# A change to a kernel

A Trainium2 kernel in raw Bass. Each change is traced through the code before it is run; then its result is given, and at the end why.

## The inputs

From the reference program:

~~~python
D_MODEL = 1024
BATCH = 1
SEQ = 256
DEPTH = 1
CHUNK = 64
ATT_HEADS = 8
HEAD_DIM = 64
ATT_WIDTH = ATT_HEADS * HEAD_DIM
LRU_WIDTH = D_MODEL - ATT_WIDTH
LRU_BLOCKS = 8
LRU_BLOCK_DIM = LRU_WIDTH // LRU_BLOCKS
CONV_WIDTH = 4
LRU_C = 8.0
Q_BLOCK = 128
N_GROUPS = 4
EXPERTS_PER_GROUP = 8
TOP_K_INNER = 2
D_EXPERT = 256
RMS_EPS = 1e-6
IN_SIZES = (ATT_WIDTH, ATT_WIDTH, ATT_WIDTH, ATT_HEADS, LRU_WIDTH, LRU_WIDTH)
IN_COLS = sum(IN_SIZES)
DEPTH_2 = 4
N_MIXERS = 3
D_FF = 2816
NORM_EPS = 1e-6
HALF_STEP = 0.5
ML_HEADS = 4
ML_DQK = D_MODEL // 8
ML_DV = D_MODEL // 4
ML_CHUNK = 64
ML_CONV = 4
ML_GATE_CAP = 15.0
ML_IN = 2 * ML_HEADS * ML_DQK + 2 * ML_HEADS * ML_DV + 2 * ML_HEADS
RW_HEAD = 64
RW_HEADS = D_MODEL // RW_HEAD
RW_LORA_W = 64
RW_LORA_A = 64
RW_LORA_G = 128
RW_LN_EPS = 64e-5
RT_HEADS = 4
RT_DK = D_MODEL // RT_HEADS
RT_DV = 2 * RT_DK
RT_CHUNK = 128
RT_ROPE_BASE = 10000.0
RT_IN = 2 * RT_HEADS * RT_DK + 2 * RT_HEADS * RT_DV
F32 = jnp.float32
def setup_inputs(seed=0):
    out = dict(first_inputs(seed))
    for name, value in second_inputs(seed + 1).items():
        if name != "x":
            out[name + "_2"] = value
    return out
def setup_inputs(seed=0):
    import zlib
    import numpy as np
    out = dict(_drawn_inputs(seed))
    spreads = {}
    factors = {'b_a': 8.0, 'b_x': 4.278, 'b_group': 2.821}
    for name, (base, spread) in spreads.items():
        noise = np.random.default_rng([zlib.crc32(name.encode()), seed]).standard_normal(out[name].shape)
        drawn = base * np.exp(spread * noise) if base else spread * noise
        out[name] = jnp.asarray(drawn.astype(out[name].dtype))
    for name, factor in factors.items():
        out[name] = (out[name] * factor).astype(out[name].dtype)
    return out
~~~

## The kernel

This version passes the check below. Parts that the changes do not touch are left out, as marked.

~~~python
from contextlib import ExitStack
import concourse.bass as bass
import numpy as np
from concourse import mybir
F32, F32R, I32 = mybir.dt.float32, mybir.dt.float32r, mybir.dt.int32
ACT, ALU = mybir.ActivationFunctionType, mybir.AluOpType
AX = mybir.AxisListType.X
P, T, D = 128, 256, 1024
KT, TT = D // P, T // P
RING, BANKS = 3, 4
PW = 256
EPS = 1e-6
# ... lines 13 to 22 left out
RW_HEADS, RW_N, RW_CHUNK = 16, 64, 64
# ... lines 24 to 80 left out
        self.norms = 0
# ... lines 82 to 88 left out
        self.hi = 0
        self.hidden = 0
        self.end = "load"
# ... lines 92 to 97 left out
        if self.end in ("plain", "norm"):
# ... lines 99 to 104 left out
        self.end = "ready"
    def norm(self, low=True):
# ... lines 107 to 109 left out
        self.end, self.times, self.late = kind, times, [self.p - 2, self.p - 1]
# ... lines 111 to 118 left out
def block_kernel(nc, d, out, consts, decays):
    ctx = ExitStack()
    with ctx:
# ... lines 122 to 136 left out
        raw = sb("raw", [P, RING, KT * PW])
        w_hi = sb("w_hi", [P, RING, KT * PW], F32R)
        w_lo = sb("w_lo", [P, RING, KT * PW], F32R)
# ... lines 140 to 143 left out
        NARROW = 36 + 16
        narrow_hi = sb("narrow_hi", [P, KT, NARROW], F32R)
        narrow_lo = sb("narrow_lo", [P, KT, NARROW], F32R)
        bias = sb("bias", [P, NARROW])
# ... lines 148 to 170 left out
        hi_made = sem("hi_made")
        lo_made = sem("lo_made")
# ... lines 173 to 179 left out
        x_quarter = sem("x_quarter")
        x_summed_act, x_summed_dve = sem("x_summed_act"), sem("x_summed_dve")
# ... lines 182 to 184 left out
        norm_hi = sem("norm_hi")
# ... lines 186 to 214 left out
        def V(name, k, n=1):
            a = VEC[name][0] + k
            return vecs[:, a:a + n]
# ... lines 218 to 225 left out
        def col_view(slot, cols=PW, rows=P):
            return raw[0:rows, slot, 0:KT * cols].rearrange("p (k c) -> p k c", c=cols)
        def row_view(slot, rows=P, tiles=2):
            return raw[0:rows, slot, 0:tiles * D].rearrange("p (k c) -> p k c", c=D)
        def act_split(act, slot, loads, used, size=KT * PW, rows=P):
# ... lines 231 to 234 left out
        def dve_split(dve, p, slot, size=KT * PW, rows=P):
# ... lines 236 to 252 left out
        def wait_evacuated(eng, n):
            eng.wait_ge(evacuated[n % BANKS], n // BANKS + 1)
# ... lines 255 to 258 left out
        def pe_columns_T(pe, b, slot, hi=act_hi, lo=act_lo, wait=None):
# ... lines 260 to 278 left out
        def pe_columns_tok(pe, b, slot, hi=act_hi, lo=act_lo):
# ... lines 280 to 294 left out
        def pe_rows(pe, slot, k0, start, hi=mix_hi, lo=mix_lo):
# ... lines 296 to 324 left out
        def pe_project(pe, c, panels, columns, first=0, **more):
# ... lines 326 to 335 left out
        def act_cross(act, c, g=None, dst=act_hi, low=True, late=True, between=None):
            norm = c.end == "norm"
            last = norm and g is None
            def acc_sum(q):
# ... lines 340 to 345 left out
                act.activation(silu_out[:, q % 2, :], acc[q][:, :], ACT.Square,
                               scale=1.0 / (32.0 * c.times), accum_out=ssq[:, q:q + 1]).then_inc(acc_summed, 1)
# ... lines 348 to 354 left out
            def high(t):
                for j in range(KT // 2):
                    act.wait_ge(turned, 8 * c.norms + 4 * t + j + 1)
                    for m in range(2):
                        k = 2 * j + m
                        last = act.activation(dst[:, k, t * P:t * P + P], turn_place(c, t, k), ACT.Copy,
                                              scale=vecs[:, g + k:g + k + 1])
                    last.then_inc(norm_hi, 1)
# ... lines 363 to 396 left out
        def dve_cross(dve, c, g=None, low=True, late=True, between=None):
# ... lines 398 to 422 left out
            def lower(t):
                for j in range(KT // 2):
                    dve.wait_ge(norm_hi, 8 * c.norms + 4 * t + j + 1)
                    for m in range(2):
                        k, tok = 2 * j + m, slice(t * P, t * P + P)
# ... lines 428 to 467 left out
        def pool_cross(pool, c, norm=True, low=True):
# ... lines 469 to 486 left out
        def pe_turn(pe, c, t, low=True):
# ... lines 488 to 499 left out
        def pe_cross(pe, c, low=True):
# ... lines 501 to 505 left out
            def wait(k):
                if k % 2 == 0:
                    pe.wait_ge(normed, 8 * (c.lows - 1) + 4 * t + k // 2 + 1)
            return wait
        def pe_half(pe, b, slot, t, wait=None):
            for k in range(KT):
                if wait:
                    wait(k)
                w, tok = slice(k * PW, k * PW + PW), slice(t * P, t * P + P)
# ... lines 515 to 541 left out
        def sp_units(sp, c, units, gate, up, down):
            p0 = c.p
# ... lines 544 to 558 left out
        def pe_units(pe, c, units):
            p0, r0 = c.p, c.n
            def pair(p, off, u0, i, between=None):
                for j in range(2):
                    pe.wait_ge(lo_made, p + (j + 1))
                    for m in range(2):
                        r = r0 + 2 + 4 * u0 + 2 * j + m
                        pe.wait_ge(evacuated[r % BANKS], 2 * i + r // BANKS)
                        pe_wide(pe, r % BANKS, (p0 + off + j) % RING, m).then_inc(tensor_done, 1)
# ... lines 568 to 576 left out
            def down(p, off, i2, u_mod, start):
                pe.wait_ge(lo_made, p + 1)
                pe.wait_ge(hidden_ready, i2)
                pe_rows(pe, (p0 + off) % RING, 2 * u_mod, start).then_inc(tensor_done, 1)
# ... lines 581 to 595 left out
            def ready(i):
                pe.wait_ge(lo_made, p0 + tail + i)
                pe.wait_ge(hidden_ready, c.hidden + units - 1 + i)
            pe_last_rows(pe, [((p0 + tail - 1 + i) % RING, mix_hi, mix_lo, 2 * ((units + i) % 2)) for i in range(2)], ready)
        def act_units(act, c, units):
            p0, r0, e0 = c.p, c.n, c.e
# ... lines 602 to 644 left out
        def dve_units(dve, c, units):
            p0, r0, hi0, e0 = c.p, c.n, c.hi, c.e
# ... lines 647 to 665 left out
            def low(h, u):
                dve.wait_ge(hi_done, u + (hi0 + 1))
                dve.tensor_tensor(mix_lo[:, 2 * h:2 * h + 2, :].rearrange("p a b -> p (a b)"), gated[:, h, :],
                                  mix_hi[:, 2 * h:2 * h + 2, :].rearrange("p a b -> p (a b)").bitcast(F32),
                                  ALU.subtract).then_inc(hidden_ready, 1)
# ... lines 671 to 677 left out
            dve.tensor_tensor(mix_lo[:, 0:2, :].rearrange("p a b -> p (a b)"), acc[0][:, :],
                              mix_hi[:, 0:2, :].rearrange("p a b -> p (a b)").bitcast(F32),
                              ALU.subtract).then_inc(hidden_ready, 1)
# ... lines 681 to 762 left out
            def done(self, ins, key, rep=0):
                assert self.count == rep * self.size + self.at[key], (key, self.count)
                self.count += 1
                ins.then_inc(self.sem, 1)
            def wait(self, eng, key, rep=0):
                eng.wait_ge(self.sem, rep * self.size + self.at[key] + 1)
# ... lines 769 to 851 left out
        def pe_att(pe, c):
# ... lines 853 to 861 left out
            def done(last):
                last.then_inc(tensor_done, 1)
            def project(x, j):
                p = c.p + A_PAN[x, j]
                pe.wait_ge(lo_made, p + 1)
                result(x, j)
                done(pe_columns_T(pe, N[x, j] % BANKS, p % RING))
# ... lines 869 to 896 left out
            def out_rows(j):
                p = c.p + len(A_PANELS) + j
                pe.wait_ge(lo_made, p + 1)
# ... lines 900 to 944 left out
            def ready(i):
                pe.wait_ge(lo_made, c.p + 13 + i)
# ... lines 947 to 950 left out
        def act_att(act, c):
# ... lines 952 to 988 left out
            def exps(h):
# ... lines 990 to 992 left out
                for t, cols, at in ((1, T, 0), (0, P, T)):
                    last = act.activation(probs[:, h % 4, at:at + cols], acc[h % 4][:, at:at + cols], ACT.Exp,
                                          bias=neg_max[:, h, t:t + 1], accum_out=sums[:, h, t:t + 1])
# ... lines 996 to 1000 left out
            def high(pair):
                att_act.done(copy(mix_hi[:, pair, :], got("values", pair)[:, 0:T]), ("high", pair))
# ... lines 1003 to 1059 left out
        def dve_att(dve, c):
# ... lines 1061 to 1067 left out
            def ahead(x, j):
                q = c.p + A_PAN[x, j] + RING
                dve_split(dve, q, q % RING)
            def conv(pair):
                wait_evacuated(dve, N["rec", pair])
                two = (2 * pair, 2 * pair + 1)
# ... lines 1074 to 1094 left out
            def lru_out(j):
                two = slice(2 * j, 2 * j + 2)
                att_dve.done(dve.tensor_tensor(lru_r[:, two, :], lru_r[:, two, :], gate_T[:, two, :], ALU.mult), ("lru", j))
            def lru_low(j):
                att_act.wait(dve, ("lru_high", j))
                mix = slice(4 + 2 * j, 6 + 2 * j)
                att_dve.done(dve.tensor_tensor(mix_lo[:, mix, :], lru_r[:, 2 * j:2 * j + 2, :], mix_hi[:, mix, :].bitcast(F32),
                                               ALU.subtract), ("lru_low", j))
            def low(pair):
                att_act.wait(dve, ("high", pair))
                read(dve.tensor_tensor(mix_lo[:, pair, :], bank[N["values", pair] % BANKS][:, 0:T],
                                       mix_hi[:, pair, :].bitcast(F32), ALU.subtract), "values", pair)
            att_dve.done(dve.memset(rec_in[:, :, 0:3], 0.0), "padded")
            dve.wait_ge(f_high, 1)
            dve.tensor_tensor(f_lo[:, :, :], f_w[:, :, :], f_hi[:, :, :].bitcast(F32), ALU.subtract).then_inc(f_low, 1)
# ... lines 1110 to 1136 left out
            dve.tensor_tensor(narrow_lo[:, :, :], narrow[:, :, :], narrow_hi[:, :, :].bitcast(F32),
                              ALU.subtract).then_inc(narrow_low, 1)
# ... lines 1139 to 1244 left out
        def sp_moe(sp, c):
# ... lines 1246 to 1248 left out
            sp.wait_ge(lo_made, MOE_PANEL)
            sp.wait_ge(order_known, 1)
            first = [sp.value_load(g_id[0:1, r:r + 1], min_val=0, max_val=GROUPS - 1) * PER_GROUP for r in range(GROUPS)]
            for (kind, u), p in MOE_PAN.items():
                at = (p - MOE_PANEL) % RAW_RING
                if p >= MOE_PANEL + RAW_RING:
                    sp.wait_ge(lo_made, p - (RAW_RING - 1))
# ... lines 1256 to 1258 left out
        def pe_moe(pe, c):
# ... lines 1260 to 1309 left out
            def columns(kind, u):
                p = MOE_PAN[kind, u]
                slot = p % RING
                pe.wait_ge(lo_made, p + 1)
                if u < DENSE:
                    pe_columns_T(pe, N[kind, u] % BANKS, slot).then_inc(tensor_done, 1)
# ... lines 1316 to 1327 left out
            def half_rows(u, half):
                p, e, r = MOE_PAN["D", u], u % PER_GROUP, u // PER_GROUP
                slot = p % RING
                if half == 0:
                    pe.wait_ge(lo_made, p + 1)
# ... lines 1333 to 1340 left out
            def rows(u):
                p = MOE_PAN["D", u]
                pe.wait_ge(lo_made, p + 1)
# ... lines 1344 to 1386 left out
        def act_moe(act, c):
# ... lines 1388 to 1394 left out
            def split(p, used):
# ... lines 1396 to 1401 left out
                act.activation(w_hi[:, p % RING, :], moe_slab(p), ACT.Copy).then_inc(hi_made, 1)
            def ahead(kind, u):
                split(MOE_PAN[kind, u] + RING, E[kind, u])
            def gather(r, half):
                b = got("gather", r, half)
                for j in range(4):
                    k = 4 * half + j
                    last = act.activation(moe_xhi[:, r - 1, k * P:k * P + P], b[:, j * P:j * P + P], ACT.Copy,
                                          scale=vecs[:, g + k:g + k + 1])
# ... lines 1411 to 1413 left out
            act.activation(e_all[:, :, :], e_all[:, :, :], ACT.Exp).then_inc(router, 1)
# ... lines 1415 to 1469 left out
        def dve_moe(dve, c):
# ... lines 1471 to 1490 left out
            def split(p):
# ... lines 1492 to 1494 left out
                dve.wait_ge(hi_made, p + 1)
                dve.tensor_tensor(w_lo[:, p % RING, :], moe_slab(p), w_hi[:, p % RING, :].bitcast(F32),
                                  ALU.subtract).then_inc(lo_made, 1)
            def ahead(kind, u):
                split(MOE_PAN[kind, u] + RING)
# ... lines 1500 to 1526 left out
            dve.tensor_tensor(e_all[:, :, :], inner[:, :, :], over(small[:, 2, :], TT, 8),
                              ALU.subtract).then_inc(router, 1)
# ... lines 1529 to 1552 left out
                    last = dve.tensor_scalar(moe_take[:, r, t, :], C("slot"), t_slot[:, t, r + 1:r + 2],
                                             rstd[:, 2 + t:3 + t], ALU.is_equal, ALU.mult)
# ... lines 1555 to 1600 left out
            def hidden_lo(u):
                h = u % 2
                dve.wait_ge(hi_done, hi0 + u + 1)
                if u < DENSE:
                    dve.tensor_tensor(mix_lo[:, 2 * h:2 * h + 2, :].rearrange("p a b -> p (a b)"), gated[:, h, :],
                                      mix_hi[:, 2 * h:2 * h + 2, :].rearrange("p a b -> p (a b)").bitcast(F32),
                                      ALU.subtract).then_inc(hidden_ready, 1)
                else:
                    dve.tensor_tensor(mix_lo[:, 2 * h:2 * h + 2, 0:P], part[h][:, 0:2 * P].rearrange("p (a b) -> p a b", a=2),
                                      mix_hi[:, 2 * h:2 * h + 2, 0:P].bitcast(F32), ALU.subtract).then_inc(hidden_ready, 1)
            def outputs(u):
                r = u // PER_GROUP - 1
                for half in range(2):
                    cols = slice(half * 512, half * 512 + 512)
                    dve.wait_ge(out_hi, 2 * r + half + 1)
                    dve.tensor_tensor(moe_xlo[:, r, cols], outs[half][:, :], moe_xhi[:, r, cols].bitcast(F32),
                                      ALU.subtract).then_inc(out_lo, 1)
# ... lines 1618 to 1645 left out
                    last = pool.tensor_scalar(moe_slot[:, r, t, :], C("slot"), t_slot[:, t, r + 1:r + 2], None, ALU.is_equal)
# ... lines 1647 to 1697 left out
        def pe_out_panels(pe, c, panels, ready, src):
            for j in range(panels - 2):
                pe.wait_ge(lo_made, c.p + j + 1)
                ready(j)
                hi, lo, k0 = src(j)
                pe_rows(pe, (c.p + j) % RING, k0, j == 0, hi, lo).then_inc(tensor_done, 1)
            def last_ready(i):
                pe.wait_ge(lo_made, c.p + panels - 1 + i)
# ... lines 1706 to 1741 left out
        def pe_ml(pe, c, r):
# ... lines 1743 to 1747 left out
            def done(last):
                last.then_inc(tensor_done, 1)
            def project(x, j):
                p = c.p + ML_PAN[x, j]
                pe.wait_ge(lo_made, p + 1)
                result(x, j)
                done((pe_columns_tok if x == "v" else pe_columns_T)(pe, N[x, j] % BANKS, p % RING))
# ... lines 1755 to 1827 left out
        def act_ml(act, c, r):
# ... lines 1829 to 1882 left out
            for h in range(4):
                b = got("num", h)
                for t in range(TT):
                    last = act.activation(ml_qk[:, 2 * h + t, :], b[:, t * T:t * T + T], ACT.Square,
                                          scale=ml_rd[:, t, h:h + 1], accum_out=ml_ss[:, t, h:h + 1])
                ml_act.done(last, f"squares{h}", r)
            ml_pool.wait(act, "rs", r)
            for h in range(2):
                for t in range(TT):
                    last = act.activation(scratch[:, t, h * ML_DV:(h + 1) * ML_DV], acc[h][:, t * T:t * T + T], ACT.Copy,
                                          scale=ml_rs[:, t, h:h + 1])
                ml_act.done(last, f"scaled{h}", r)
            projected("o", 2)
            def high(j):
                ml_dve.wait(act, f"out{j}", r)
                ml_act.done(act.activation(mix_hi[:, 2 * j:2 * j + 2, :], ml_o[:, 2 * j:2 * j + 2, :], ACT.Copy), f"high{j}", r)
# ... lines 1899 to 1908 left out
        def dve_ml(dve, c, r):
# ... lines 1910 to 1919 left out
            def ahead(x, j):
                q = c.p + ML_PAN[x, j] + RING
                dve_split(dve, q, q % RING)
# ... lines 1923 to 1996 left out
            def low(j):
                k = slice(2 * j, 2 * j + 2)
                ml_act.wait(dve, f"high{j}", r)
                ml_dve.done(dve.tensor_tensor(mix_lo[:, k, :], ml_o[:, k, :], mix_hi[:, k, :].bitcast(F32),
                                              ALU.subtract), f"low{j}", r)
# ... lines 2002 to 2062 left out
        def pe_rt(pe, c):
# ... lines 2064 to 2068 left out
            def done(last):
                last.then_inc(tensor_done, 1)
            def project(x, j):
                p = c.p + RT_PAN[x, j]
                pe.wait_ge(lo_made, p + 1)
                result(x, j)
                done((pe_columns_tok if x == "v" else pe_columns_T)(pe, N[x, j] % BANKS, p % RING))
# ... lines 2076 to 2134 left out
        def act_rt(act, c):
# ... lines 2136 to 2159 left out
            def high(h):
                rt_dve.wait(act, f"mixed{h}")
                for i in range(2):
                    hi, lo, k = rt_out(4 * h + 2 * i)
                    act.activation(hi[:, k:k + 2, :], rt_g[:, 4 * h + 2 * i:4 * h + 2 * i + 2, :],
                                   ACT.Copy).then_inc(hi_done, 1)
# ... lines 2166 to 2196 left out
        def dve_rt(dve, c):
# ... lines 2198 to 2200 left out
            def ahead(x, j):
                q = c.p + RT_PAN[x, j] + RING
                dve_split(dve, q, q % RING)
# ... lines 2204 to 2240 left out
                dve.wait_ge(tensor_done, E["S", h])
# ... lines 2242 to 2253 left out
            def mixed(h):
                for i in range(2):
                    n = N["turn", h, i]
                    dve.wait_ge(tensor_done, E["turn", h, i])
                    wait_evacuated(dve, N["g", 2 * h + i])
                    g = rt_g[:, 4 * h + 2 * i:4 * h + 2 * i + 2, :]
                    dve.tensor_tensor(g, bank[n % BANKS][:, :].rearrange("p (m t) -> p m t", m=2), g,
                                      ALU.mult).then_inc(evacuated[n % BANKS], 1)
                wait_evacuated(dve, N["turn", h, 0])
                wait_evacuated(dve, N["turn", h, 1])
                rt_dve.done(dve.nop(), f"mixed{h}")
            def low(h):
                for i in range(2):
                    hi, lo, k = rt_out(4 * h + 2 * i)
                    dve.wait_ge(hi_done, c.hi + 2 * h + i + 1)
                    rt_dve.done(dve.tensor_tensor(lo[:, k:k + 2, :], rt_g[:, 4 * h + 2 * i:4 * h + 2 * i + 2, :],
                                                  hi[:, k:k + 2, :].bitcast(F32), ALU.subtract), f"low{2 * h + i}")
# ... lines 2271 to 2305 left out
        def pool_rt(pool, c):
# ... lines 2307 to 2311 left out
            for h in range(4):
                rt_act.wait(pool, f"squares{h}")
                two = slice(2 * h, 2 * h + 2)
# ... lines 2315 to 2319 left out
        KAPPA = float(np.exp(-0.5))
        L, CHUNKS = RW_CHUNK, T // RW_CHUNK
        (rw_s0,) = layout("rw_low", ("s0", [P, 8, T]), at=scratch_at)
        (rw_g,) = layout("rw_gate", ("g", [P, 8, T]), at=scratch_at + 8192)
        rw_h, rw_xx, rw_r, rw_k, rw_v, rw_a, rw_w, rw_tmp, rw_end, rw_norm, rw_mean, rw_var, rw_ka = layout(
# ... lines 2325 to 2333 left out
        chunked = lambda a: a[:, :, :].rearrange("p (c x) t -> p c (x t)", c=CHUNKS)
        rw_Z, rw_Y, rw_inv = chunked(rw_s0), chunked(rw_xx), chunked(rw_w)
        rw_rhs, rw_u = rw_tmp[:, 0, :], rw_tmp[:, 1, :]
        RW_MIXES = ["k", "w", "a", "g", "r", "v"]
        RW_MU = {"r": 0, "k": 1, "v": 2, "w": 3, "a": 4, "g": 5}
        RW_PANELS, RW_ODD = 18, {}
        RW_PAN = {"k": 0, "l1": 4, "l2": 5, "r": 6, "v": 10, "out": 14}
        rw_extra, rw_extra2 = sem("rw_extra_loaded"), sem("rw_extra2_loaded")
        rw_mixed, rw_mhi, rw_mlow = sem("rw_mixed"), sem("rw_mixed_high"), sem("rw_mixed_low")
# ... lines 2343 to 2350 stand in the diff
            RW_EV += [(x, ch, l) for ch in range(CHUNKS) for x in "YX" if x == "Y" or l < 5]
        for ch in range(CHUNKS):
            RW_EV += [("rhs", ch, 0), ("rhs", ch, 1)]
            RW_EV += [("u", ch, 0), ("u", ch, 1)] + [("turn", ch - 2)] * (ch >= 2)
            RW_EV += [("S", ch, 0), ("S", ch, 1)] * (ch < 3) + [("y", ch, 0), ("y", ch, 1)]
        RW_EV += [("turn", 2), ("turn", 3, 0), ("turn", 3, 1)]
# ... lines 2357 to 2363 stand in the diff
        for ch in range(CHUNKS):
            RW_DVE += [("low", ch - 3)] * (ch >= 3)
            RW_DVE += [("centre", ch - 1), ("var", ch - 1)] * (ch >= 1)
            RW_DVE += [("S", ch, 0), ("S", ch, 1)] * (ch < 3)
            RW_DVE += [("scale", ch - 1)] * (ch >= 1) + [("out", ch - 2)] * (ch >= 2)
# ... lines 2369 to 2375 stand in the diff
        rw_act = Steps("rw_act", RW_ACT)
        rw_pool = Steps("rw_pool", ["ka", "norm", "bonus"] + [("rstd", *p) for ch in range(CHUNKS) for p in RW_PARTS[ch]])
        def rw_places(c):
            return {k: c.n + j for k, j in RW_RES.items()}, {k: c.e + j for k, j in RW_DONE.items()}
        def rw_moved(c):
# ... lines 2381 to 2386 stand in the diff
            w = d["rw_w_rkv_2"][0].rearrange("i (k p) c -> i p k c", p=P)
            def project(x, i):
                for j in range(4):
                    p = c.p + RW_PAN[x] + j
                    sp_panel(sp, p, p % RING, [(col_view(p % RING), w[i, :, :, j * PW:j * PW + PW])])
            project("k", 1)
            p = c.p + RW_PAN["l1"]
            v = col_view(p % RING)
            sp.wait_ge(lo_made, p - (RING - 1))
# ... lines 2396 to 2400 left out
            sp.wait_ge(lo_made, p - (RING - 1))
# ... lines 2402 to 2410 left out
        def pe_rw(pe, c):
# ... lines 2412 to 2416 left out
            def done(last):
                last.then_inc(tensor_done, 1)
            def mix_ready(x):
                i = RW_MIXES.index(x)
                def wait(k):
# ... lines 2422 to 2430 stand in the diff
                    done(pe_columns_T(pe, N[x, j] % BANKS, p % RING, hi, lo, wait=mix_ready(x) if j == 0 else None))
            project("k")
            p = c.p + RW_PAN["l1"]
            pe.wait_ge(lo_made, p + 1)
            for x in "wag":
                b = B("l1", x)
                hi, lo = rw_set(x)
# ... lines 2438 to 2447 left out
            for t in range(TT):
                for k in range(KT):
                    last = pe.matmul(b[:, 16 * t + 2 * k:16 * t + 2 * k + 2], rw_r[:, k, t * P:t * P + P], C("head_sel"),
                                     start=True, stop=True)
            done(last)
            p = c.p + RW_PAN["l2"]
            pe.wait_ge(lo_made, p + 1)
            for i, x in enumerate("wag"):
                pe.wait_ge(rw_lora_low, i + 1)
                for j in range(4):
                    b = B("l2", x, j)
                    for m in range(2):
                        w = slice((x == "g") * D + (2 * j + m) * P, (x == "g") * D + (2 * j + m) * P + P)
# ... lines 2461 to 2466 stand in the diff
                for m in range(2):
                    for t in range(TT):
                        k = 2 * j + m
                        for par in range(2):
                            last = pe.matmul(b[64 * par:64 * par + 64, m * T + t * P:m * T + t * P + P],
# ... lines 2472 to 2478 stand in the diff
                b = B("bonus", j)
                done(pe.matmul(b[:, :], C("head_ones"), rw_s0[:, 2 * j:2 * j + 2, :].rearrange("p a t -> p (a t)"),
                               start=True, stop=True))
            def each(k0=0, k1=8):
                for k in range(k0, k1):
                    for par in range(2):
                        yield k, slice(64 * par, 64 * par + 64)
            rw_dve.wait(pe, "tilde")
            for ch in range(CHUNKS):
                tok = slice(ch * L, ch * L + L)
                for x, left, right in (("T", rw_a, rw_h), ("BT", rw_h, rw_a), ("ak", rw_k, rw_h), ("rb", rw_a, rw_r),
# ... lines 2490 to 2496 left out
            for l in range(1, 6):
                for ch in range(CHUNKS):
                    b = B("Z", ch, l)
                    rw_dve.wait(pe, ("link", ch, l))
# ... lines 2501 to 2530 left out
            def turn(*part):
                b = B("turn", *part)
                rw_dve.wait(pe, ("scale", *part))
# ... lines 2534 to 2538 left out
            for ch in range(CHUNKS):
                for half in range(2):
                    if ch == 0:
                        rw_dve.wait(pe, ("inv", 3))
                        done(parts(half, acc[half], local(rw_ak, 0), chunk_of(rw_v, 0), True, True))
                    else:
                        rw_dve.wait(pe, ("S", ch - 1, half))
# ... lines 2546 to 2549 left out
                for half in range(2):
                    b = B("u", ch, half)
                    rw_act.wait(pe, ("rhs", ch, half))
# ... lines 2553 to 2570 left out
                if ch < 3:
                    for half in range(2):
                        rw_act.wait(pe, ("rhs", ch, half))
# ... lines 2574 to 2578 left out
            pe_out_panels(pe, c, 4, lambda j: rw_dve.wait(pe, ("low", 3, j // 2)), lambda j: (mix_hi, mix_lo, 2 * j))
            c.ends("norm")
        def act_rw(act, c):
            late, p0 = c.late, c.p
            act_cross(act, c, norm_col(1, 2), rw_h, low=False, late=False)
# ... lines 2584 to 2587 left out
                return bank[N[key] % BANKS]
            def read(last, *key):
                last.then_inc(evacuated[N[key] % BANKS], 1)
            def high(x, quarters=range(4)):
                i = RW_MIXES.index(x)
                if i >= 2 and 0 in quarters:
# ... lines 2594 to 2600 stand in the diff
                    act.wait_ge(rw_extra, 32)
                elif p == RW_PAN["l2"]:
                    act.wait_ge(rw_extra2, 32)
                q = p0 + p
                act_split(act, q % RING, loads(q), used)
            def lora(i, x, rows, f):
                b = got("l1", x)
                act.wait_ge(rw_cleared, 1)
# ... lines 2609 to 2617 stand in the diff
                two = slice(2 * j, 2 * j + 2)
                act.activation(rw_k[:, two, :], b[:, :].rearrange("p (m t) -> p m t", m=2), ACT.Copy)
                for m in range(2):
                    k = 2 * j + m
                    act.activation(rw_v[:, k, :], b[:, m * T:m * T + T], ACT.Copy, scale=V("k_k", k))
                    last = act.activation(rw_r[:, k, :], b[:, m * T:m * T + T], ACT.Square, scale=V("k_k", k))
                read(last, "k", j)
                ahead(j + 3, E["k", j])
                if j == 1:
                    high("w")
            high("a")
            lora(0, "w", slice(0, 64), ACT.Tanh)
            high("g")
            lora(1, "a", slice(64, 128), ACT.Copy)
            high("r")
            lora(2, "g", slice(0, 128), ACT.Sigmoid)
            ahead(7, E["l1", "g"])
# ... lines 2635 to 2640 stand in the diff
                    for m in range(2):
# ... lines 2642 to 2673 stand in the diff
                read(act.activation(rw_v[:, 2 * j:2 * j + 2, :], b[:, :].rearrange("p (m t) -> p m t", m=2), ACT.Copy),
                     "v", j)
                ahead(13 + j, E["v", j])
            rw_dve.wait(act, "bonus")
            for ch in range(CHUNKS):
                for x, dst in (("V2", rw_v), ("K2", rw_k), ("B2", rw_a)):
                    b = got(x, ch)
                    read(act.activation(dst[:, :, ch * L:ch * L + L], b[:, :].rearrange("p (k s) -> p k s", s=L), ACT.Copy),
# ... lines 2682 to 2686 left out
            def square(*part):
                k0, k1 = rw_cols(part)
                cols = slice(k0 * L, k1 * L)
                rw_dve.wait(act, ("centre", *part))
                rw_act.done(act.activation(rw_Z[:, part[0], cols], rw_Y[:, part[0], cols], ACT.Square), ("square", *part))
            def high_out(*part):
                k0, k1 = rw_cols(part)
                rw_dve.wait(act, ("out", *part))
# ... lines 2695 to 2724 left out
        def dve_rw(dve, c):
            own, p0 = own_dve, c.p
            dve_cross(dve, c, norm_col(1, 2), low=False, late=False)
            N, E = rw_places(c)
            def got(*key):
                dve.wait_ge(tensor_done, E[key])
# ... lines 2731 to 2751 stand in the diff
            def lora(i):
                dve.wait_ge(rw_lora_high, i + 1)
                dve.tensor_tensor(rw_lora_lo[:, i, :], rw_lora[:, i, :], rw_lora_hi[:, i, :].bitcast(F32),
# ... lines 2755 to 2792 stand in the diff
                two = slice(2 * j, 2 * j + 2)
                last = dve.tensor_tensor(rw_h[:, two, :], rw_v[:, two, :], b[:, :].rearrange("p (m t) -> p m t", m=2),
# ... lines 2795 to 2800 stand in the diff
            rw_act.wait(dve, "e+")
            rw_dve.wait(dve, "kk")
            rw_dve.done(dve.tensor_tensor(rw_a[:, :, :], rw_a[:, :, :], rw_xx[:, :, :], ALU.mult), "b+")
            ahead(10)
            rw_act.wait(dve, "e-")
            kk, e = (a[:, :, :].rearrange("p k (c s) -> p k c s", s=L) for a in (rw_h, rw_w))
            for k in range(KT):
                dve.tensor_scalar(kk[:, k, :, 0:1], kk[:, k, :, 0:1], -1.0, None, ALU.mult)
                last = dve.scalar_tensor_tensor(kk[:, k, :, 1:L], kk[:, k, :, 1:L], -1.0, e[:, k, :, 0:L - 1],
# ... lines 2810 to 2812 left out
            dve.wait_ge(rw_mlow, 24)
# ... lines 2814 to 2821 left out
            rw_dve.wait(dve, "prod")
            dve.tensor_tensor(rw_k[:, :, :], rw_k[:, :, :], rw_xx[:, :, :], ALU.mult)
            rw_dve.done(dve.tensor_tensor(rw_r[:, :, :], rw_r[:, :, :], rw_w[:, :, :], ALU.mult), "tilde")
            for j in range(4):
                b = got("bonus", j)
                two = slice(2 * j, 2 * j + 2)
                wait_evacuated(dve, N["v", j])
                if j == 3:
                    wait_evacuated(dve, N["bonus", 2])
# ... lines 2831 to 2833 left out
            wait_evacuated(dve, N["bonus", 3])
# ... lines 2835 to 2838 left out
            rw_dve.wait(dve, "tilde")
# ... lines 2840 to 2843 left out
            for ch in range(CHUNKS):
                inv, yt, z = eight(rw_inv[:, ch, :]), eight(rw_Y[:, ch, :]), eight(rw_Z[:, ch, :])
                dve.wait_ge(tensor_done, E["T", ch])
# ... lines 2847 to 2853 left out
                tok = slice(ch * L, ch * L + L)
# ... lines 2855 to 2887 left out
            def var(*part):
                k0, k1 = rw_cols(part)
                rw_act.wait(dve, ("square", *part))
                rw_dve.done(dve.tensor_reduce(rw_var[:, part[0], k0:k1], eight(rw_Z[:, part[0], k0 * L:k1 * L]), AX, ALU.add),
                            ("var", *part))
            def scale(*part):
                k0, k1 = rw_cols(part)
                y = eight(rw_Y[:, part[0], k0 * L:k1 * L])
                rw_pool.wait(dve, ("rstd", *part))
                rw_dve.done(dve.tensor_tensor(y, y, spread(rw_var[:, part[0], k0:k1], k1 - k0), ALU.mult), ("scale", *part))
            def out(*part):
                k0, k1 = rw_cols(part)
                ch = part[0]
                tok = slice(ch * L, ch * L + L)
                y = eight(rw_Y[:, ch, k0 * L:k1 * L])
                b = got("turn", *part)
                rw_pool.wait(dve, "bonus")
# ... lines 2905 to 2907 left out
            def low_out(*part):
                k0, k1 = rw_cols(part)
                rw_act.wait(dve, ("high", *part))
                rw_dve.done(dve.tensor_tensor(mix_lo[:, k0:k1, part[0] * L:part[0] * L + L], eight(rw_Y[:, part[0], k0 * L:k1 * L]),
                                              mix_hi[:, k0:k1, part[0] * L:part[0] * L + L].bitcast(F32), ALU.subtract), ("low", *part))
            def state(ch, half):
                cols = slice(256 * half, 256 * half + 256)
                new, old = rw_S[:, (ch + 1) % 2, cols], rw_S[:, ch % 2, cols]
                end = rw_end[:, 4 * half:4 * half + 4, ch:ch + 1].to_broadcast([P, 4, RW_N])
                dve.wait_ge(tensor_done, E["S", ch, half])
# ... lines 2918 to 2949 left out
            dve_ahead(dve, c.p)
            dve_ahead(dve, c.p + 1)
            c.p += 4; c.e += 4
            c.ends("norm")
        def pool_rw(pool, c):
# ... lines 2955 to 2966 stand in the diff
            own_pool(last)
            for j in range(4):
                two = slice(2 * j, 2 * j + 2)
                last = pool.tensor_tensor(rw_bonus[:, two, :], rw_bonus[:, two, :], rw_g[:, two, :], ALU.mult)
            own_pool(last)
            for k in range(KT):
                last = pool.tensor_scalar(rw_g[:, k, :], rw_g[:, k, :], V("ln_g", k), None, ALU.mult)
            rw_pool.done(last, "bonus")
            for ch in range(CHUNKS):
                for part in RW_PARTS[ch]:
                    k0, k1 = rw_cols(part)
                    v = rw_var[:, ch, k0:k1]
                    rw_dve.wait(pool, ("var", *part))
# ... lines 2980 to 3074 left out
~~~

## The check

Each version is built for the chip and then run in the instruction-level simulator with its race detector on. The run must end, and the outputs must be finite and agree with the reference within bounds. A version can fail by a data race, a semaphore race, a deadlock, NaN or inf, wrong values, a read of memory that it has not written, or a refusal by the build. The simulator fills memory that was never written with NaN and refuses most reads of bytes that still belong to an earlier tile.

## Change 1, to the kernel above

~~~diff
--- before.py
+++ after.py
@@ -2343,8 +2343,8 @@
         rw_lora_high, rw_lora_low = sem("rw_lora_high"), sem("rw_lora_low")
         rw_cleared = sem("rw_cleared")
         RW_EV = [("k", j) for j in range(4)] + [("l1", x) for x in "wag"] + [("sum",)]
-        RW_EV += [("l2", x, j) for x in "wag" for j in range(4)] + [("norm", j) for j in range(4)]
-        RW_EV += [(x, j) for x in "rv" for j in range(4)] + [("bonus", j) for j in range(4)]
+        RW_EV += [("l2", x, j) for x in "wag" for j in range(4)] + [("r", 0)] + [("norm", j) for j in range(4)]
+        RW_EV += [("r", j) for j in range(1, 4)] + [("v", j) for j in range(4)] + [("bonus", j) for j in range(4)]
         RW_EV += [(x, c) for c in range(CHUNKS) for x in ("T", "BT", "ak", "rb", "rk", "V2", "K2", "B2")]
         for l in range(1, 6):
             RW_EV += [("Z", ch, l) for ch in range(CHUNKS)]
@@ -2357,7 +2357,7 @@
         RW_DONE = {k: j + 1 for j, k in enumerate(RW_EV)}
         RW_RES = {k: j for j, k in enumerate(k for k in RW_EV if k[0] not in ("T", "rhs", "S"))}
         RW_PARTS = {ch: [(ch,)] if ch < 3 else [(3, 0), (3, 1)] for ch in range(CHUNKS)}
-        RW_DVE = ["xx", "kprime", "kk", "b+", "a-", "prod", "tilde", "bonus"] + [("link", ch, 1) for ch in range(CHUNKS)]
+        RW_DVE = ["xx"] + [("kprime", j) for j in range(4)] + ["kk", "b+", "a-", "prod", "tilde", "bonus"] + [("link", ch, 1) for ch in range(CHUNKS)]
         for l in range(2, 6):
             RW_DVE += [("link", ch, l) for ch in range(CHUNKS)]
         RW_DVE += [("inv", ch) for ch in range(CHUNKS)]
@@ -2369,7 +2369,7 @@
         RW_DVE += [("centre", 3, 0), ("centre", 3, 1), ("low", 1), ("var", 3, 0), ("var", 3, 1), ("out", 2)]
         RW_DVE += [("scale", 3, 0), ("scale", 3, 1), ("low", 2), ("out", 3, 0), ("low", 3, 0), ("out", 3, 1), ("low", 3, 1)]
         rw_dve = Steps("rw_dve", RW_DVE)
-        RW_ACT = ["m", "e+", "end", "e-"]
+        RW_ACT = [("m", j) for j in range(4)] + ["e+", "end", "e-"]
         for ch in range(CHUNKS):
             RW_ACT += [("rhs", ch, 0), ("rhs", ch, 1)] + [("square", ch - 1)] * (ch >= 1) + [("high", ch - 2)] * (ch >= 2)
         RW_ACT += [("square", 3, 0), ("square", 3, 1), ("high", 2), ("high", 3, 0), ("high", 3, 1)]
@@ -2381,6 +2381,8 @@
             c.p += 14; c.n += len(RW_RES); c.e += len(RW_EV)
         def rw_set(x):
             return (mix_hi, mix_lo) if RW_MIXES.index(x) % 2 else (act_hi, act_lo)
+        def rw_mix(x):
+            return rw_s0 if x in "wgv" else rw_a
         def rw_cols(part):
             return (0, 8) if len(part) == 1 else (4 * part[1], 4 * part[1] + 4)
         def sp_rw(sp, c):
@@ -2422,9 +2424,9 @@
                     if k % 2 == 0:
                         pe.wait_ge(rw_mlow, 4 * i + k // 2 + 1)
                 return wait
-            def project(x):
+            def project(x, panels=range(4)):
                 hi, lo = rw_set(x)
-                for j in range(4):
+                for j in panels:
                     p = c.p + RW_PAN[x] + j
                     pe.wait_ge(lo_made, p + 1)
                     B(x, j)
@@ -2461,6 +2463,7 @@
                         last = split_product(pe, b[:, m * T:m * T + T], w_hi[:, p % RING, w], w_lo[:, p % RING, w],
                                              rw_lora_hi[:, i, :], rw_lora_lo[:, i, :], True, True)
                     done(last)
+            project("r", [0])
             rw_pool.wait(pe, "norm")
             for j in range(4):
                 b = B("norm", j)
@@ -2472,7 +2475,7 @@
                                              rw_norm[:, t, 2 * k + par:2 * k + par + 1].to_broadcast([P, RW_N]), ident,
                                              start=True, stop=True)
                 done(last)
-            project("r")
+            project("r", range(1, 4))
             project("v")
             rw_dve.wait(pe, "prod")
             for j in range(4):
@@ -2594,7 +2597,7 @@
                     act.wait_ge(tensor_done, E[{"a": ("k", 3), "g": ("l1", "w"), "r": ("l1", "a"), "v": ("l1", "g")}[x]])
                 for q in quarters:
                     act.wait_ge(rw_mixed, 4 * i + q + 1)
-                    act.activation(rw_set(x)[0][:, 2 * q:2 * q + 2, :], rw_s0[:, 2 * q:2 * q + 2, :],
+                    act.activation(rw_set(x)[0][:, 2 * q:2 * q + 2, :], rw_mix(x)[:, 2 * q:2 * q + 2, :],
                                    ACT.Copy).then_inc(rw_mhi, 1)
             def ahead(p, used):
                 if p == RW_PAN["l1"]:
@@ -2609,9 +2612,8 @@
                 read(act.activation(rw_lora[rows, i, :], b[rows, 0:T], f), "l1", x)
                 wait_evacuated(act, N["l1", x])
                 act.activation(rw_lora_hi[:, i, :], rw_lora[:, i, :], ACT.Copy).then_inc(rw_lora_high, 1)
-            high("k", (0, 1))
+            high("k")
             ahead(1, e0)
-            high("k", (2, 3))
             ahead(2, e0)
             for j in range(4):
                 b = got("k", j)
@@ -2635,6 +2637,7 @@
             b = got("sum")
             read(act.activation(rw_norm[:, :, :].rearrange("p t h -> p (t h)"), b[:, 0:32], ACT.Copy), "sum")
             act.wait_ge(rw_lora_low, 3)
+            act.wait_ge(rw_mlow, 20)
             for x, dst, v in (("w", rw_w, "w0"), ("a", rw_a, "a0")):
                 for j in range(4):
                     b = got("l2", x, j)
@@ -2642,32 +2645,42 @@
                         k = 2 * j + m
                         last = act.activation(dst[:, k, :], b[:, m * T:m * T + T], ACT.Sigmoid, bias=V(v, k))
                     read(last, "l2", x, j)
-            rw_pool.wait(act, "ka")
-            for j in range(4):
-                wait_evacuated(act, N["l2", "a", j])
-                for k in (2 * j, 2 * j + 1):
-                    last = act.activation(rw_r[:, k, :], rw_a[:, k, :], ACT.Identity, scale=V("k_a", k),
-                                          bias=rw_ka[:, k:k + 1])
-            rw_act.done(last, "m")
             for j in range(4):
                 b = got("l2", "g", j)
                 read(act.activation(rw_g[:, 2 * j:2 * j + 2, :], b[:, :].rearrange("p (m t) -> p m t", m=2), ACT.Copy),
                      "l2", "g", j)
-            ahead(8, E["l2", "g", 3])
-            rw_dve.wait(act, "kprime")
-            for j in range(4):
+            def blend(j):
+                if j >= 2:
+                    rw_dve.wait(act, ("kprime", j - 2))
+                else:
+                    rw_pool.wait(act, "ka")
+                wait_evacuated(act, N["l2", "a", j])
+                for m in range(2):
+                    k = 2 * j + m
+                    last = act.activation(rw_tmp[:, j % 2, m * T:m * T + T], rw_a[:, k, :], ACT.Identity, scale=V("k_a", k),
+                                          bias=rw_ka[:, k:k + 1])
+                rw_act.done(last, ("m", j))
+            def r_copy(j):
                 b = got("r", j)
                 read(act.activation(rw_r[:, 2 * j:2 * j + 2, :], b[:, :].rearrange("p (m t) -> p m t", m=2), ACT.Copy),
                      "r", j)
-                ahead(9 + j, E["r", j])
-                if j == 0:
-                    high("v")
-                    rw_dve.wait(act, "xx")
-                    rw_act.done(act.activation(rw_xx[:, :, :], rw_w[:, :, :], ACT.Exp, scale=KAPPA), "e+")
-                elif j == 1:
-                    rw_act.done(act.activation(rw_end[:, :, :], rw_w[:, :, L - 1::L], ACT.Exp, scale=-KAPPA), "end")
-                    rw_act.wait(act, "end")
-                    rw_act.done(act.activation(rw_w[:, :, :], rw_w[:, :, :], ACT.Exp, scale=-KAPPA), "e-")
+            for j in range(4):
+                blend(j)
+            r_copy(0)
+            ahead(8, E["l2", "g", 3])
+            ahead(9, E["r", 0])
+            high("v")
+            rw_dve.wait(act, "xx")
+            rw_act.done(act.activation(rw_xx[:, :, :], rw_w[:, :, :], ACT.Exp, scale=KAPPA), "e+")
+            r_copy(1)
+            ahead(10, E["r", 1])
+            rw_act.done(act.activation(rw_end[:, :, :], rw_w[:, :, L - 1::L], ACT.Exp, scale=-KAPPA), "end")
+            rw_act.wait(act, "end")
+            rw_act.done(act.activation(rw_w[:, :, :], rw_w[:, :, :], ACT.Exp, scale=-KAPPA), "e-")
+            r_copy(2)
+            ahead(11, E["r", 2])
+            r_copy(3)
+            ahead(12, E["r", 3])
             rw_dve.wait(act, "kk")
             for j in range(4):
                 b = got("v", j)
@@ -2731,21 +2744,23 @@
                 return bank[N[key] % BANKS]
             def read(last, *key):
                 last.then_inc(evacuated[N[key] % BANKS], 1)
-            def mix(x, quarters=range(4)):
-                i = RW_MIXES.index(x)
+            def mixed(x, k, tok):
+                return dve.scalar_tensor_tensor(rw_mix(x)[:, k, tok], rw_xx[:, k, tok], V("mu", 8 * RW_MU[x] + k),
+                                                rw_h[:, k, tok], ALU.mult, ALU.add)
+            def mix(x):
+                i, reuse = RW_MIXES.index(x), {"a": "k", "g": "w", "r": "a", "v": "g"}
+                for q in range(4):
+                    if x in reuse:
+                        dve.wait_ge(rw_mlow, 4 * RW_MIXES.index(reuse[x]) + q + 1)
+                    for k in (2 * q, 2 * q + 1):
+                        last = mixed(x, k, slice(0, T))
+                    last.then_inc(rw_mixed, 1)
+            def low(x, quarters=range(4)):
+                hi, lo = rw_set(x)
                 for q in quarters:
-                    if i:
-                        dve.wait_ge(rw_mlow, 4 * (i - 1) + q + 1)
-                    for k in (2 * q, 2 * q + 1):
-                        last = dve.scalar_tensor_tensor(rw_s0[:, k, :], rw_xx[:, k, :], V("mu", 8 * RW_MU[x] + k),
-                                                        rw_h[:, k, :], ALU.mult, ALU.add)
-                    last.then_inc(rw_mixed, 1)
-            def low(x):
-                hi, lo = rw_set(x)
-                for q in range(4):
                     two = slice(2 * q, 2 * q + 2)
                     dve.wait_ge(rw_mhi, 4 * RW_MIXES.index(x) + q + 1)
-                    dve.tensor_tensor(lo[:, two, :], rw_s0[:, two, :], hi[:, two, :].bitcast(F32),
+                    dve.tensor_tensor(lo[:, two, :], rw_mix(x)[:, two, :], hi[:, two, :].bitcast(F32),
                                       ALU.subtract).then_inc(rw_mlow, 1)
             def ahead(p):
                 dve_split(dve, p0 + p, (p0 + p) % RING)
@@ -2755,38 +2770,46 @@
                                   ALU.subtract).then_inc(rw_lora_low, 1)
             for q in range(4):
                 two = slice(2 * q, 2 * q + 2)
+                dve.wait_ge(norm_hi, 8 * (c.norms - 1) + q + 1)
+                dve.tensor_scalar(rw_xx[:, two, 0:1], rw_h[:, two, 0:1], -1.0, None, ALU.mult)
+                own(dve.tensor_tensor(rw_xx[:, two, 1:P], rw_h[:, two, 0:P - 1], rw_h[:, two, 1:P], ALU.subtract))
+                for k in (2 * q, 2 * q + 1):
+                    mixed("k", k, slice(0, P))
+            for q in range(4):
+                two = slice(2 * q, 2 * q + 2)
                 dve.wait_ge(norm_hi, 8 * (c.norms - 1) + 4 + q + 1)
-                dve.tensor_scalar(rw_xx[:, two, 0:1], rw_h[:, two, 0:1], -1.0, None, ALU.mult)
-                own(dve.tensor_tensor(rw_xx[:, two, 1:T], rw_h[:, two, 0:T - 1], rw_h[:, two, 1:T], ALU.subtract))
-                mix("k", [q])
-            low("k")
+                own(dve.tensor_tensor(rw_xx[:, two, P:T], rw_h[:, two, P - 1:T - 1], rw_h[:, two, P:T], ALU.subtract))
+                for k in (2 * q, 2 * q + 1):
+                    last = mixed("k", k, slice(P, T))
+                last.then_inc(rw_mixed, 1)
+                if q:
+                    low("k", [q - 1])
+            low("k", [3])
             ahead(1)
+            mix("w")
             ahead(2)
-            mix("w")
+            mix("a")
+            low("w")
             ahead(3)
-            low("w")
-            ahead(4)
-            mix("a")
-            ahead(5)
+            mix("g")
             low("a")
             lora(0)
-            mix("g")
             low("g")
+            mix("r")
             lora(1)
-            mix("r")
-            ahead(6)
+            low("r")
             lora(2)
-            low("r")
-            ahead(7)
             mix("v")
             for j in range(4):
                 wait_evacuated(dve, N["l2", "w", j])
                 for k in (2 * j, 2 * j + 1):
                     last = dve.tensor_tensor_scan(rw_w[:, k, :], C("restart"), rw_w[:, k, :], 0.0, ALU.mult, ALU.add)
             rw_dve.done(last, "xx")
-            ahead(8)
-            rw_act.wait(dve, "m")
-            rw_dve.done(dve.tensor_tensor(rw_k[:, :, :], rw_k[:, :, :], rw_r[:, :, :], ALU.mult), "kprime")
+            for j in range(4):
+                two = slice(2 * j, 2 * j + 2)
+                rw_act.wait(dve, ("m", j))
+                rw_dve.done(dve.tensor_tensor(rw_k[:, two, :], rw_k[:, two, :],
+                                              rw_tmp[:, j % 2, :].rearrange("p (m t) -> p m t", m=2), ALU.mult), ("kprime", j))
             dve.wait_ge(rw_mixed, 24)
             for j in range(4):
                 b = got("norm", j)
@@ -2795,6 +2818,8 @@
                                          ALU.mult)
                 read(last, "norm", j)
             wait_evacuated(dve, N["norm", 3])
+            dve.wait_ge(lo_made, p0 + 8)
+            ahead(8)
             rw_dve.done(dve.tensor_tensor(rw_a[:, :, :], rw_a[:, :, :], rw_h[:, :, :], ALU.mult), "kk")
             low("v")
             ahead(9)
@@ -2955,12 +2980,22 @@
             pool.wait_ge(x_quarter, 4 * c.x)
             pool.memset(rw_lora[:, 0:2, :], 0.0).then_inc(rw_cleared, 1)
             rw_pool.done(pool.tensor_scalar(rw_ka[:, :], V("k_a", 0, 8), -1.0, 1.0, ALU.mult, ALU.add), "ka")
+            p0 = c.p
             pool_cross(pool, c, low=False)
             N, E = rw_places(c)
+            def lower_part(p):
+                slot = (p0 + p) % RING
+                pool.wait_ge(lo_made, p0 + p)
+                pool.wait_ge(hi_made, p0 + p + 1)
+                pool.tensor_tensor(w_lo[:, slot, :], raw[:, slot, :], w_hi[:, slot, :].bitcast(F32),
+                                   ALU.subtract).then_inc(lo_made, 1)
+            for p in (4, 5, 6):
+                lower_part(p)
             wait_evacuated(pool, N["sum",])
             norm = rw_norm[:, :, :].rearrange("p t h -> p (t h)")
             own_pool(pool.tensor_scalar(norm, norm, 1e-24, None, ALU.max))
             rw_pool.done(pool.tensor_tensor(norm, norm, exponent[:, 0:32], ALU.pow), "norm")
+            lower_part(7)
             rw_dve.wait(pool, "bonus")
             for k in range(KT):
                 last = pool.tensor_scalar(rw_bonus[:, k, :], rw_bonus[:, k, :], V("ln_b", k), None, ALU.add)
~~~

### Trace

1. The diff, hunk by hunk.
 - RW_EV: ("r",0) moves ahead of the four norms, shifting N (banks) and E (tensor_done).
 - RW_DVE: "kprime" becomes four steps. RW_ACT: "m" becomes four steps.
 - rw_mix: k, a and r are mixed in rw_a; w, g and v in rw_s0.
 - PE: project takes a panel list, and panel r0 runs before norm.
 - ACT: high reads rw_mix; high("k") is whole; a wait rw_mlow 20 is added; m goes through rw_tmp; r copies are reordered.
 - DVE: xx and mix k run per token half; mixes and lows are reordered; ahead(4) to ahead(7) go; a wait on lo_made p0+8 precedes ahead(8).
 - Pool: lower_part does panels 4, 5, 6 and 7 and increments lo_made.

2. Build-time order of Steps. `assert self.count == rep * self.size + self.at[key]` demands list order. DVE does xx, kprime 0 to 3, kk, b+. ACT does blend 0 to 3, then e+, end, e-. Both match. PE emits l2, r0, norm 0 to 3, r1 to r3, v, bonus, equal to the new RW_EV.

3. Token halves. Does the first pass touch h columns that ACT has not written? `norm_hi` reaches 8n+q+1 when k=2q and 2q+1 of t=0 are done. The first pass reads h 0:128 only. The second waits 8n+4+q+1 and reads 127:256. Both xx subtracts carry own before mixed reads them. Each half covers its columns once, so values are kept.
 For q=1, low("k",[0]) waits rw_mhi 1, which ACT gives in high("k") after rw_mixed 1; DVE has already incremented that in trip q=0. No cycle.

4. Two mix buffers. Can a mix overwrite one still being read?
 - a waits rw_mlow q+1 (k); g waits 4+q+1 (w); r waits 8+q+1 (a); v waits 12+q+1 (g).
 - Each low waits rw_mhi first, so ACT's high read has also ended.
 - The DVE order of lows is k, w, a, g, r, giving 4, 8, 12, 16, 20, as the indices need.
 The sigmoid of l2 "a" then writes rw_a; `act.wait_ge(rw_mlow, 20)` covers low r. This closes the overwrite.
 Is rw_a free at the earlier first write? It sits in the same layout as rw_h and rw_xx, written at the same stage; offsets are in left-out lines, and nothing printed shows an overlap with live bytes.

5. lo_made from two engines. DVE does panels 1, 2, 3, and ahead(3) brings it to p0+4. Pool's lower_part(4) waits p0+4 and hi_made p0+5, then gives p0+5. Panel 5 waits p0+5, panel 6 waits p0+6, panel 7 waits p0+7 and gives p0+8. DVE's `dve.wait_ge(lo_made, p0 + 8)` stands before ahead(8). Every increment that changes engine therefore follows the one before it through a wait, DVE's others follow in its own order, and a threshold has just one meaning. No semaphore race.

6. Panel bytes. Pool reads raw and w_hi and writes w_lo over the full 2048 columns, all SBUF, so the Trainium skill's ban on GpSimd touching PSUM is not involved. raw reuse: SP waits lo_made p-2, which means panel p-3 was lowered, whichever engine did it. w_lo reuse: ACT splits panel 7 after E["l1","g"], so hi_made p0+8 implies the readers of slot 4 are done. Panel 8 follows E["l2","g",3]; panel 9 follows E["r",0]. These orders carry over to Pool and DVE through hi_made.
 Pool's p0 is taken before pool_cross, as ACT and DVE take theirs before their own cross. How earlier Pool code advances c.p is left out; rw_moved advances p, n and e together.

7. Can Pool start late enough to hang? Panel 4 needs ACT ahead(4), which needs k1, which needs lo_made p0+2 from ahead(1). DVE reaches ahead(3) after mix w, ahead(2), mix a and low w. ACT's high("w") comes at j=1 after ahead(4) and needs rw_mixed 8, already given. Panel 6 needs k3, which needs p0+4. PE l1 w then runs at p0+5.
 On DVE, low a waits ACT's high a, issued before lora(0). lora(0) waits ACT's copy, which waits l1 w. low g waits high g; mix r precedes lora(1), and ACT's lora(1) precedes high r. lora(2) needs l1 g, hence rw_mlow 16, which low g gave. The chain ends.

8. PSUM banks with r0 inserted. In order g0, g1, g2, g3, r0, n0, n1, n2, n3, r1 on four banks: r0 waits for g0, n0 for g1, n2 for g3, n3 for r0, and r1 for n0. ACT evacuates all g, then blends, then r_copy(0). blend(2) needs kprime 0 and blend(3) needs kprime 1; DVE gets there after mix v and the scan, which need rw_mlow 16 and l2 w, both earlier. So r0 is evacuated before n3 is required.
 The DVE norm loop then ends, and panel 8 needs hi_made p0+9 from ahead(8), which comes after r_copy(0). Pool's lower_part(7) follows norm and needs ahead(7), issued before ACT's sum copy. No cycle.

9. rw_tmp as the m buffer. Its two rows are also rw_rhs and rw_u, later 512-wide operands. blend(0), (1) and (2) use rows 0, 1, 0; row 0 is rewritten only after kprime 0 and row 1 after kprime 1. DVE waits m_j before reading. Later writes of rhs sit behind bonus, inv and PE steps that DVE reaches after kprime. Bytes are written before they are read.

10. rw_r, rw_a and rw_xx afterwards. r_copy(0) writes rw_r, whose squares were read by the sum matmuls, and ACT has passed got("sum"). kk rewrites rw_a after kprime 3, hence after m3, ACT's last read. rw_h is rewritten after rw_mixed 24. e+ overwrites rw_xx after "xx", which follows mix v in DVE order. The former kprime wait before r_copy is no longer needed, since m has left rw_r.

11. The tail. ACT's r_copy(1) needs p0+8 from Pool and n0's evacuation; r_copy(2) needs p0+9, r_copy(3) needs p0+10. DVE gives the first of those after the norm loop and the second in ahead(9), after low v, whose high v follows ACT ahead(9). e+ precedes r_copy(1), while DVE's wait for e+ comes after ahead(9); ACT ahead(10) needs raw 10 at lo_made p0+8. All are satisfied in order.

12. Weighing. No fault was found. The riskiest access is Pool's increment of lo_made beside DVE's, closed by `pool.wait_ge(lo_made, p0 + p)` and `dve.wait_ge(lo_made, p0 + 8)`. The residue is the left-out layout and Pool cursor. The forecast is a pass.

Verdict before the run: it passes the check (chance of passing: 80 in 100).

### Result

The version passed the check. It also gave the right result on a Trainium2 chip.

## Why change 1 passed

A near version failed with a data race:

~~~text
RaceCondition: Single-core race (core 0)
WRITE(rw_low_s0_150) without proper synchronization with prior op WRITE(scratch_66) which is Activation instruction #780, but this WRITE is only synchronized with Activation instructions through #777.
Prior Instruction I-3400 : ACT Activation wait:S[x_quarter]>=27 out=[dt.float32@scratch_66_set+1024:[[2048, 128], [1, 512]], dt.float32@ssq_62_set+6:[[8, 128], [1, 1]]] in=[dt.float32@X_49_set+1024:[[2048, 128], [1, 512]], 0, 0.03125, 0] func=ActivationFunctionType.Square  update:S[x_summed_act]++1
[cut]
~~~

From that version to this one:

~~~diff
--- before.py
+++ after.py
@@ -2383,5 +2383,5 @@
             return (mix_hi, mix_lo) if RW_MIXES.index(x) % 2 else (act_hi, act_lo)
         def rw_mix(x):
-            return rw_a if x in "wg" else rw_s0
+            return rw_s0 if x in "wgv" else rw_a
         def rw_cols(part):
             return (0, 8) if len(part) == 1 else (4 * part[1], 4 * part[1] + 4)
@@ -2638,5 +2638,5 @@
             read(act.activation(rw_norm[:, :, :].rearrange("p t h -> p (t h)"), b[:, 0:32], ACT.Copy), "sum")
             act.wait_ge(rw_lora_low, 3)
-            act.wait_ge(rw_mlow, 16)
+            act.wait_ge(rw_mlow, 20)
             for x, dst, v in (("w", rw_w, "w0"), ("a", rw_a, "a0")):
                 for j in range(4):
@@ -2749,5 +2749,5 @@
                                                 rw_h[:, k, tok], ALU.mult, ALU.add)
             def mix(x):
-                i, reuse = RW_MIXES.index(x), {"a": "k", "g": "w", "r": "a", "v": "r"}
+                i, reuse = RW_MIXES.index(x), {"a": "k", "g": "w", "r": "a", "v": "g"}
                 for q in range(4):
                     if x in reuse:
~~~

The delicate place is the early start of the `k` mix. The first pass now runs after only `dve.wait_ge(norm_hi, 8 * (c.norms - 1) + q + 1)`, the count for the first token half, while ACT may still be squaring the second half into `scratch`. The code places `rw_s0` with `at=scratch_at`, and the message shows it colliding with `scratch_66`.

In this version `return rw_s0 if x in "wgv" else rw_a` sends `k` to `rw_a`, so that early write stays off scratch. The first writer of `rw_s0` is `mix("w")`, after every second-half wait `8 * (c.norms - 1) + 4 + q + 1`.

The near version sent `k` to `rw_s0`. Its write was ordered only through Activation instruction #777, while the Square writing scratch is #780. The message does not name the later writer; it is likely DVE's `mixed("k", k, slice(0, P))`. The rule is the race detector's: two writes to the same bytes need an ordering. In the passing kernel `mix("k", [q])` also wrote `rw_s0`, but behind the second-half wait.

The other two differences fit the swap: `r` now ends in `rw_a`, so the sigmoid waits `rw_mlow` 20, and `v` shares `rw_s0` with `g`, so it waits on `g`.

The trace in hindsight. The forecast was right, but the deciding point was only half reached. Step 3 recounted the two `norm_hi` thresholds correctly, and step 4 asked "Is rw_a free at the earlier first write?", then rested on left-out offsets. It did not use the printed `at=scratch_at`, which shows why `rw_s0` is the dangerous buffer for `k`.

Step 12 gave "Pool's increment of lo_made" as the riskiest access; the near version's run shows the choice of buffer for `k` to be a real one.

Step 6's "readers of slot 4" is false: `RING` is 3, so slots are 0 to 2; panel 4 is meant, in slot `(p0 + 4) % RING`.

The result settles, for this build and run, the doubts about `rw_a`'s place and Pool's `p0`.

To carry over. When a write is moved ahead to an earlier threshold, check which other name shares its destination's bytes, and whether the earlier wait still covers that name's last writer, here ACT's Square into scratch.
